# A change to a kernel

A Trainium2 kernel in Tile. Each change is traced through the code before it is run; then its result is given, and at the end why.

## The inputs

From the reference program:

~~~python
D_MODEL = 1024
BATCH = 1
SEQ = 512
DEPTH = 1
CTX_LEN = 256
GRID_W = 64
ATTN_HEADS = 8
ATTN_KV_HEADS = 2
ATTN_GROUP = ATTN_HEADS // ATTN_KV_HEADS
HEAD_DIM = 128
ROPE_AXIS_DIM = HEAD_DIM // 2
ROPE_THETA = 10000.0
Q_BLOCK = 128
GDN_HEADS = 8
GDN_DK = 128
GDN_DV = 128
GDN_CHUNK = 64
SHORT_CONV = 3
D_FF = 2816
FFN_CONV = 3
NORM_EPS = 1e-6
ATTN_Q_W = ATTN_HEADS * HEAD_DIM
ATTN_KV_W = ATTN_KV_HEADS * HEAD_DIM
GDN_QK_W = GDN_HEADS * GDN_DK
GDN_V_W = GDN_HEADS * GDN_DV
GDN_CONV_W = 2 * GDN_QK_W + GDN_V_W
IN_SPLITS = (ATTN_KV_W, ATTN_KV_W, GDN_CONV_W, 2 * GDN_HEADS, 2 * GDN_HEADS, ATTN_Q_W, GDN_V_W, 2 * D_MODEL)
CTX_COLS = 2 * ATTN_KV_W + GDN_CONV_W + 4 * GDN_HEADS
IN_COLS = CTX_COLS + ATTN_Q_W + GDN_V_W + 2 * D_MODEL
kernel_name = 'hybrid_gqa_gdn_convffn_prefix_block'
_drawn_inputs = setup_inputs
def setup_inputs(seed: int = 0) -> dict:
    key = jax.random.key(seed)
    ks = jax.random.split(key, 22)
    f32 = jnp.float32
    def dense(k, shape, fan_in, s=1.0):
        return s * (fan_in ** -0.5) * jax.random.normal(k, shape, f32)
    dt = jnp.exp(jax.random.uniform(ks[10], (DEPTH, 2, GDN_HEADS), f32,
                                    minval=math.log(1e-3), maxval=math.log(1e-1)))
    return {
        'x': jax.random.normal(ks[0], (BATCH, SEQ, D_MODEL), f32),
        'c': jax.random.normal(ks[1], (BATCH, D_MODEL), f32),
        'ctx': jax.random.normal(ks[2], (BATCH, CTX_LEN, D_MODEL), f32),
        'c_ctx': jax.random.normal(ks[3], (D_MODEL,), f32),
        'w_mod': dense(ks[4], (DEPTH, D_MODEL, 6 * D_MODEL), D_MODEL, 0.5),
        'b_mod': 0.02 * jax.random.normal(ks[5], (DEPTH, 6 * D_MODEL), f32),
        'w_in': dense(ks[6], (DEPTH, D_MODEL, IN_COLS), D_MODEL),
        'q_norm_w': 1.0 + 0.05 * jax.random.normal(ks[7], (DEPTH, HEAD_DIM), f32),
        'k_norm_w': 1.0 + 0.05 * jax.random.normal(ks[8], (DEPTH, HEAD_DIM), f32),
        'conv_qkv_w': dense(ks[9], (DEPTH, SHORT_CONV, GDN_CONV_W), SHORT_CONV),
        'a_log': jnp.log(jax.random.uniform(ks[11], (DEPTH, 2, GDN_HEADS), f32, minval=1.0, maxval=16.0)),
        'dt_bias': dt + jnp.log(-jnp.expm1(-dt)),
        'gdn_norm_w': 1.0 + 0.05 * jax.random.normal(ks[12], (DEPTH, GDN_DV), f32),
        'w_pa': dense(ks[13], (DEPTH, ATTN_Q_W, D_MODEL), ATTN_Q_W),
        'w_pd': dense(ks[14], (DEPTH, GDN_V_W, D_MODEL), GDN_V_W),
        'w_out': dense(ks[15], (DEPTH, D_MODEL, D_MODEL), D_MODEL),
        'w_up': dense(ks[16], (DEPTH, D_MODEL, 2 * D_FF), D_MODEL),
        'ffn_conv_w': dense(ks[17], (DEPTH, FFN_CONV, 2 * D_FF), FFN_CONV),
        'ffn_conv_b': 0.02 * jax.random.normal(ks[18], (DEPTH, 2 * D_FF), f32),
        'w_down': dense(ks[19], (DEPTH, D_FF, D_MODEL), D_FF),
        'final_norm_w': 1.0 + 0.05 * jax.random.normal(ks[20], (D_MODEL,), f32),
    }
def setup_inputs(seed=0):
    import zlib
    import numpy as np
    out = dict(_drawn_inputs(seed))
    spreads = {}
    factors = {'ctx': 5.821,
     'c_ctx': 3.131,
     'b_mod': 2.933,
     'q_norm_w': 8.0,
     'k_norm_w': 8.0,
     'gdn_norm_w': 8.0,
     'ffn_conv_b': 8.0}
    for name, (base, spread) in spreads.items():
        noise = np.random.default_rng([zlib.crc32(name.encode()), seed]).standard_normal(out[name].shape)
        drawn = base * np.exp(spread * noise) if base else spread * noise
        out[name] = jnp.asarray(drawn.astype(out[name].dtype))
    for name, factor in factors.items():
        out[name] = (out[name] * factor).astype(out[name].dtype)
    return out
~~~

## The kernel

This version passes the check below. Parts that the changes do not touch are left out, as marked.

~~~python
from contextlib import ExitStack
import concourse.bass as bass
import concourse.tile as tile
from concourse import mybir
F32 = mybir.dt.float32
F32R = mybir.dt.float32r
AF = mybir.ActivationFunctionType
ALU = mybir.AluOpType
AX = mybir.AxisListType
PSUM = bass.MemoryType.PSUM
DRAM = bass.MemoryType.DRAM
P = 128
D = 1024
KT = 8
NL = 512
NCX = 256
NA = NL + NCX
DFF = 2816
NFF = DFF // P
EPS = 1e-6
HD = 128
NH = 8
NP = 4
BIG = 1e30
NG, NX = 4, 1
NRM = "dve"
SOLVE = 2500000
POPS = (1, 3, 5, 7)
CHUNK, WK, W0, W1, RI, RS, RO = 1, 10, 76, 0, 3.0, 2.8, 2.0
RI0 = 2.4
NB = 6 - NX
# ... lines 32 to 45 stand in the diff
DAT = [(int(DA[i]), int(DA[i + 1])) for i in range(0, len(DA), 2)]
KPIN, LAG, FQ = 1, 3, 4
LPIN = 1
LORD = 'x0 x1 x2 w0 w1 h0 h1 w2 w3 w4 w5 w6 w7'
WB = 8
P0 = 1
GL = 4
UH = 3
OH = 3
D0, D1 = 4, 10
U0, U1 = 2, 5
RW = 10
AKP = 18
SPOOL = [int(c) for c in '123']
AP2 = 7
PIN = 1
RA = .6
F0, F1, F2, F3 = 3, 1, 1, 1
HCO, QO = 16, 16
AQ, AK, AM, AR = 24, 10, 32, 10
C_ID, C_ONE, C_MS, C_MI, C_TRI = 0, 128, 256, 512, 768
# ... lines 67 to 73 stand in the diff
    pinned = [False]
    class Ordered:
        def matmul(self, *a, **k):
            i = nc.tensor.matmul(*a, **k)
            return tc.keep_in_program_order(i) if pinned[0] else i
        def transpose(self, *a, **k):
            i = nc.tensor.transpose(*a, **k)
            return tc.keep_in_program_order(i) if pinned[0] else i
    T = Ordered()
    class Pairs(list):
        def __getitem__(self, i):
            if not isinstance(i, tuple):
                return list.__getitem__(self, i)
            return list.__getitem__(self, i[1] // 2)[:, i[1] % 2, i[2]]
    es = ExitStack()
    def dump(name, ap):
        if dbg is not None and name in dbg:
            SP.dma_start(dbg[name], ap)
# ... lines 92 to 98 left out
    def tt(out, a, b, op, eng=None):
        put((eng or V).tensor_tensor(out=out, in0=a, in1=b, op=op))
    def ts(out, a, s1, op0, s2=None, op1=None, eng=None):
        if op1 is None:
            (eng or V).tensor_scalar(out=out, in0=a, scalar1=s1, scalar2=None, op0=op0)
        else:
            (eng or V).tensor_scalar(out=out, in0=a, scalar1=s1, scalar2=s2, op0=op0, op1=op1)
    def stt(out, a, s, b, op0, op1):
        V.scalar_tensor_tensor(out=out, in0=a, scalar=s, in1=b, op0=op0, op1=op1)
    def act(out, a, f=AF.Copy, **kw):
        put(A.activation(out, a, f, **kw))
    def split(hi, lo, src):
        act(hi, src)
        tt(lo, src, hi, ALU.subtract)
    def mm3(ps, wh, wl, xh, xl, k, n):
        T.matmul(ps, wh, xh, start=(k == 0), stop=False)
        T.matmul(ps, wh, xl, start=False, stop=False)
        T.matmul(ps, wl, xh, start=False, stop=(k == n - 1))
    def mm(ps, a, b, start=True, stop=True):
        T.matmul(ps, a, b, start=start, stop=stop)
    with es:
        cp = es.enter_context(tc.tile_pool(name="cp", bufs=1))
        dp = es.enter_context(tc.tile_pool(name="dp", bufs=1, space=DRAM))
        ws = es.enter_context(tc.tile_pool(name="ws", bufs=2))
# ... lines 123 to 133 left out
        cr = es.enter_context(tc.tile_pool(name="cr", bufs=1, side="right"))
        cst = cr.tile([P, C_TRI], F32, name="cst")
        with sooner():
            SP.dma_start(cst[:, 0:C_MS], consts[:, 0:C_MS])
        ident = cst[:, C_ID:C_ID + 128]
        ones = cst[:, C_ONE:C_ONE + 128]
        msk_s = (cst[:, C_MS:C_MS + 128], cst[:, C_MS + 128:C_MS + 256])
        msk_i = (cst[:, C_MI:C_MI + 128], cst[:, C_MI + 128:C_MI + 256])
        cpad = cp.tile([P, S_END + 128], F32, name="col")
        col = cpad[:, 0:S_END]
        with sooner():
            SP.dma_start(col, cols)
        for o in (8, 32):
            ts(col[:, S_BMOD + o:S_BMOD + o + 8], col[:, S_BMOD + o:S_BMOD + o + 8], 1.0, ALU.add)
        mhalf = cp.tile([P, 32], F32, name="mhalf")
        V.memset(mhalf, -0.5)
        half6 = cpad[:, S_END:S_END + 6]
        G.memset(half6, 0.5)
        epss = {v: cpad[:, S_END + 6 + i:S_END + 7 + i] for i, v in enumerate((1.0, 4.0, 512.0))}
        for v, t in epss.items():
            G.memset(t, v * EPS)
        mod = cr.tile([P, 48], F32, name="mod")
        modc = cp.tile([P, 16], F32, name="modc")
        def rsqrt(out, a, s, eps):
            n = a.shape[1]
            ts(out, a, s, ALU.mult, eps, ALU.add)
            tt(out, out, mhalf[:, 0:n], ALU.pow, G)
# ... lines 161 to 163 left out
        def transpose(out, in_):
            T.transpose(out, in_, ident)
        def mbank():
            return mmp.tile([P, 512], F32, name="mb", tag="mm")
        def m2bank():
            return mmp2.tile([P, 512], F32, name="mc", tag="mc")
        def xbank():
            return xps.tile([P, 4, P], F32, name="xb", tag="x")
        flat = lambda t: t.rearrange("p a b -> p (a b)")
        def load_w(src, nk=KT, pool=None, bufs=OH, n=None):
            raw = ws.tile([P, 1024], F32, name="wraw", tag="wraw", bufs=2)
            hi = (pool or ws).tile([P, 1024], F32R, name="whi", tag="whi", bufs=bufs if pool else 3)
            lo = (pool or ws).tile([P, 1024], F32R, name="wlo", tag="wlo", bufs=bufs if pool else 3)
            n = n or nk * P
            with first() if pool is None else ExitStack():
                SP.dma_start(raw[:, 0:n], src)
                act(hi[:, 0:n], raw[:, 0:n])
                tt(lo[:, 0:n], raw[:, 0:n], hi[:, 0:n], ALU.subtract, G if pinned[0] and POOLW else V)
            return hi, lo
        def gemm(ps, w, xh, xl, k0=0, n=KT, tot=KT):
            hi, lo = w
            for k in range(n):
                ks = slice(k * P, k * P + P)
                mm3(ps, hi[:, ks], lo[:, ks], xh[:, k0 + k, :], xl[:, k0 + k, :], k0 + k, tot)
# ... lines 188 to 208 left out
        hxp = hx_es.enter_context(tc.tile_pool(name="hxp", bufs=1, side="right"))
        hxH = hxp.tile([P, KT, NL], F32R, name="hxH")
        hxL = Pairs()
        hx_pair = lambda dt: hxp.tile([P, 2, NL], dt, name="hxL", tag="hxL", bufs=KT // 2)
        st_es = ExitStack()
        stp = st_es.enter_context(tc.tile_pool(name="stp", bufs=1, side="right", reuse_waits="tile"))
        hc_es = ExitStack()
        hcp = hc_es.enter_context(tc.tile_pool(name="hcp", bufs=1, side="right"))
        hcH = hcp.tile([P, KT, NCX], F32R, name="hcH")
        hcL = Pairs()
        hc_pair = lambda dt: hcp.tile([P, 2, NCX], dt, name="hcL", tag="hcL", bufs=KT // 2)
        def cbuf():
            return stp.tile([P, NA], F32, name="co", tag="co", bufs=3)
        def gemm_steps(ps, w, xh, xl, n=KT, k0=0, tot=KT):
            hi, lo = w
# ... lines 224 to 242 left out
        def conv_proj(tile_idx, out, with_ctx):
# ... lines 244 to 246 left out
            t1 = stp.tile([P, NA], F32, name="t1", tag="t1", bufs=2)
# ... lines 248 to 254 left out
        def tokens(h, part, src):
# ... lines 256 to 260 left out
            def piece(c0, m):
                pb = xbank()
                for i in range(m):
                    transpose(pb[:, i, :], src[:, (c0 + i) * P:(c0 + i + 1) * P])
                with first():
                    if part == 1:
                        act(o[:, c0 * P:(c0 + m) * P], flat(pb)[:, 0:m * P])
                    if part != 2:
                        for i in range(m):
                            act(pb[:, i, :], pb[:, i, :], AF.Square, accum_out=kss[:, c0 + i:c0 + i + 1])
                    if part == 2:
                        for i in range(c0, c0 + m):
                            act(o[:, i * P:(i + 1) * P], pb[:, i - c0, :], AF.Copy, scale=hks[h][:, i:i + 1])
            def finish():
                with first():
                    if part != 0:
                        SP.dma_start((None, ktd, vtd)[part][h], o)
                    if part != 2:
                        rr, q = (rkq, rkk)[part][h], (128.0, 1.0)[part]
                        act(rr, kss[:, 0:n], AF.Identity, scale=q, bias=epss[4 * q])
                        tt(rr, rr, mhalf[:, 0:n], ALU.pow, G)
                    if part == 1:
                        act(hks[h], kss[:, 0:n], AF.Identity, scale=0.25, bias=epss[1.0])
                        tt(hks[h], hks[h], half6, ALU.pow, G)
# ... lines 285 to 290 left out
        def defer(fn, age):
            late.append((tick[0] + age, fn))
# ... lines 293 to 300 left out
        def head_out(h, part, o):
            if part != 2:
                SP.dma_start((qTd, kTd)[part][h], o[:, 0:(NL if part == 0 else NA)])
            defer(lambda: tokens(h, part, o), (AQ, age[0], age[0])[part])
        def z_proj(h):
            ps = mbank()
            yield from gemm_steps(ps, load_w(w_cm[24 + h]), hxH, hxL)
            with first():
                tz = stp.tile([P, 512], F32, name="tz", tag="t1", bufs=2)
                act(tz, ps, AF.Tanh, scale=0.5)
                o = cbuf()
                stt(o[:, 0:NL], tz, 1.0, ps, ALU.add, ALU.mult)
                SP.dma_start(szd[h], o[:, 0:NL])
        def gate_proj(c, pool=None):
            ps = mbank()
            yield from gemm_steps(ps, load_w(w_cm[32 + c]), hxH, hxL)
            with first():
                o = pool.tile([P, NL], F32, name="go", tag="gt", bufs=2) if pool else cbuf()
                act(o[:, 0:NL], ps, AF.Tanh, scale=0.5)
                SP.dma_start(tdr[c], o[:, 0:NL])
        def late_mods():
            cw = lmp[0].tile([P, D], F32, name="cw")
            ms = lmp[0].tile([P, 32], F32, name="ms")
            def row():
                return lmp[0].tile([P, D], F32, name="wl", tag="wl", bufs=2)
            SP.dma_start(cw, rows[R_C:R_END].partition_broadcast(P))
            th = row()
            act(th, cw, AF.Tanh, scale=0.5)
            stt(cw, th, 1.0, cw, ALU.add, ALU.mult)
            yield
            for j in range(24):
                wl = row()
                SP.dma_start(wl, w_mod2[j])
                tc.keep_in_program_order(V.scalar_tensor_tensor(out=wl, in0=wl, scalar=0.5, in1=cw, op0=ALU.mult, op1=ALU.mult,
                                                                accum_out=ms[:, j:j + 1]))
                if j % 8 == 7:
                    tt(mod[:, 9 + j:17 + j], ms[:, j - 7:j + 1], col[:, S_BMOD + 9 + j:S_BMOD + 17 + j], ALU.add)
                yield
        def gate_mods(pool, fs):
            two_rows = lambda: fs.tile([P, 2, D], F32, name="wl2", tag="ot")
            cw = pool.tile([P, D], F32, name="cw2")
            ms = pool.tile([P, 8], F32, name="ms2")
            SP.dma_start(cw, rows[R_C:R_END].partition_broadcast(P))
            th = two_rows()
            act(th[:, 0], cw, AF.Tanh, scale=0.5)
            stt(cw, th[:, 0], 1.0, cw, ALU.add, ALU.mult)
            yield
            for j in range(0, 8, 2):
                wl = two_rows()
                SP.dma_start(wl, w_mod2[24 + j:26 + j].rearrange("j p d -> p j d"))
                yield
                for i in range(2):
                    tc.keep_in_program_order(V.scalar_tensor_tensor(out=wl[:, i], in0=wl[:, i], scalar=0.5, in1=cw, op0=ALU.mult,
                                                                    op1=ALU.mult, accum_out=ms[:, j + i:j + i + 1]))
                yield
            tt(mod[:, 40:48], ms, col[:, S_BMOD + 40:S_BMOD + 48], ALU.add)
# ... lines 357 to 362 left out
        order = [(h + i % 2, part) for h in range(0, NH, 2) for i, part in enumerate((1, 1, 2, 2))]
# ... lines 364 to 371 left out
        with m1_es:
            m1 = m1_es.enter_context(tc.tile_pool(name="m1", bufs=1))
            mps = m1_es.enter_context(tc.tile_pool(name="mps", bufs=NB, space=PSUM))
            xs = []
            wms = []
            def ordered_load(out, in_):
                i = SP.dma_start(out, in_)
                if LPIN:
                    tc.keep_in_program_order(i)
            hw = []
            for op in LORD.split():
                i = int(op[1])
                with sooner():
                    if op[0] == "w":
                        wms.append(m1.tile([P, 4, 512], F32, name="wm", tag="in", bufs=WB))
                        ordered_load(wms[i], w_mod1[i // 2, i % 2])
                    elif op[0] == "h":
                        h, part = order[i]
# ... lines 390 to 406 stand in the diff
            cs32 = m1.tile([P, KT, 32], F32, name="cs32")
            G.memset(cs32, 0.0)
# ... lines 409 to 425 stand in the diff
                if k0 == 0:
                    mpm[nb] = mps.tile([P, 512], F32, name="pm", tag="pm", bufs=PMB)
                ps = mpm[nb]
                for k in range(k0, k1):
                    q = slice(32 * (k % 4), 32 * (k % 4) + 32)
                    mm(ps[q], cs32[:, k, :], wms[2 * nb + k // 4][:, k % 4, :], k < 4, k >= 4)
                if k1 == KT:
                    mrows[nb] = m1.tile([P, 512], F32, name="mrow", tag="mrow", bufs=2)
                    act(mrows[nb], ps)
            def mod_cols(nb, mrow):
                pst = xbank()[:, 0, 0:8].rearrange("p (a b) -> p a b", b=2)
                for i in range(4):
                    mm(pst[:, i, :], mrow[:, i * P:(i + 1) * P], sel)
                ks = slice(2 * nb, 2 * nb + 2)
# ... lines 440 to 486 stand in the diff
                for i in range(4 * n):
                    mm(pz, wz[:, 0:P], wz)
            def step(what, i):
                if what == "g":
                    with sooner():
                        gemv(i)
                elif what in "ab":
                    with sooner():
                        gemv(i, 0 if what == "a" else 4, 4 if what == "a" else KT)
                elif what == "m":
                    with sooner():
                        mod_cols(i, mrows[i])
# ... lines 499 to 507 stand in the diff
                elif what in "qr":
                    early_proj(i, slice(0, 1) if what == "q" else slice(1, NS))
                else:
                    early_proj(i)
            for op in ORD.split():
                step(op[0], int(op[1:]))
            pinned[0] = False
            for (h, part), (ps, pc) in zip(order[:NS], hps):
                o = cbuf()
                t1 = stp.tile([P, NA], F32, name="t1", tag="t1", bufs=2)
                conv_taps(t1, 8 * part + h, pc, 0, NCX)
                conv_taps(t1, 8 * part + h, ps, NCX, NL)
                conv_silu(o, t1, NA)
                head_out(h, part, o)
        dump("mod", mod)
        dump("modc", modc)
        v3 = lambda t: t.rearrange("p (a b) -> p a b", b=128)
        def decays(g1):
            rowt = g1.tile([P, 32], F32, name="rowt")
            SP.dma_start(rowt, rows[R_A:R_C].partition_broadcast(P))
            trt = g1.tile([P, 2, P], F32, name="trt")
            SP.dma_start(flat(trt), consts[:, C_TRI:C_COS])
# ... lines 530 to 534 left out
            s1 = g1.tile([P, 96], F32, name="s1")
            s2 = g1.tile([P, 96], F32, name="s2")
            pl = g1.tile([P, 96], F32, name="pl")
            v4 = lambda t: t.rearrange("p (d h c) -> p d h c", d=2, h=8)
            for d in range(2):
                act(v4(beta)[:, d], psc[:, :, d * 8:d * 8 + 8].rearrange("p c h -> p h c"), AF.Tanh, scale=0.5)
                tt(v4(da)[:, d], psc[:, :, 16 + d * 8:24 + d * 8].rearrange("p c h -> p h c"),
                   rowt[:, 16 + d * 8:24 + d * 8].unsqueeze(2).to_broadcast([P, 8, 6]), ALU.add)
            ts(beta, beta, 1.0, ALU.add, 0.5, ALU.mult)
            act(rowt[:, 0:16], rowt[:, 0:16], AF.Exp)
            act(e1, da, AF.Abs)
            act(e1, e1, AF.Exp, scale=-1.0)
            ts(s1, e1, 2.0, ALU.add)
            V.reciprocal(s1, s1)
            tt(s1, s1, e1, ALU.mult)
            tt(s2, s1, s1, ALU.mult)
            ts(pl, s2, 1.0 / 15, ALU.mult)
            for c in (13, 11, 9, 7, 5, 3):
                stt(pl, pl, 1.0 / c, s2, ALU.add, ALU.mult)
            stt(pl, pl, 1.0, s1, ALU.add, ALU.mult)
            ts(pl, pl, 2.0, ALU.mult)
            stt(da, da, 0.0, pl, ALU.max, ALU.add)
            for d in range(2):
                tt(v4(da)[:, d], v4(da)[:, d], rowt[:, d * 8:d * 8 + 8].unsqueeze(2).to_broadcast([P, 8, 6]), ALU.mult)
            ts(da, da, -1.0, ALU.mult)
# ... lines 560 to 563 left out
            mm(pg[:, 0:48], tri[0], da[:, 0:48])
            mm(pg[:, 48:96], tri[1], da[:, 48:96])
            mm(pg[:, 128:224], ones, da)
            V.tensor_copy(gam, pg[:, 0:96])
            ts(ngam, gam, -1.0, ALU.mult)
            act(eg, gam, AF.Exp)
            tt(kdec, pg[:, 128:224], gam, ALU.subtract)
# ... lines 571 to 573 left out
            pgt = xbank()[0:96, 0, :]
            T.transpose(pgt, gam, ident)
            gsb = g1.tile([96, P], F32, name="gsb")
            V.tensor_copy(gsb, pgt)
            SP.dma_start(gamdr, gsb)
        at_es = ExitStack()
        ap_ = at_es.enter_context(tc.tile_pool(name="ap", bufs=1))
        KH = ap_.tile([P, 2, NA], F32R, name="KH")
        KL = ap_.tile([P, 2, NA], F32R, name="KL")
# ... lines 583 to 585 left out
        QH = [ap_.tile([P, 2, NL], F32R, name=f"QH{i}") for i in range(4)]
        QL = [ap_.tile([P, 2, NL], F32R, name=f"QL{i}") for i in range(4)]
        kv_es = ExitStack()
        with kv_es:
            kvp = kv_es.enter_context(tc.tile_pool(name="kvp", bufs=1, reuse_waits="tile"))
            kps = kv_es.enter_context(tc.tile_pool(name="kps", bufs=1, space=PSUM, reuse_waits="tile"))
# ... lines 592 to 595 left out
            for (o, ti, r) in ((kA, 0, R_KW), (kB, 1, R_KS), (qA, 0, R_QW), (qB, 1, R_QS)):
                tt(v3(o), v3(tabs[:, ti, :]), wrow[:, r:r + 128].unsqueeze(1).to_broadcast([P, 4, 128]), ALU.mult, G if TG else V)
            def rope(out, src, ta, tb, tmp):
                tt(v3(out), v3(src), ta.unsqueeze(1).to_broadcast([P, 2, 128]), ALU.mult)
                b4 = tb.rearrange("p (a two f) -> p a two f", two=2, f=32)
                for hf in range(2):
                    for h in range(2):
                        s5 = src[:, h * 128:h * 128 + 128].rearrange("p (a two f) -> p a two f", two=2, f=32)
                        o5 = tmp[:, h * 128:h * 128 + 128].rearrange("p (a two f) -> p a two f", two=2, f=32)
                        tt(o5[:, :, hf, :], s5[:, :, 1 - hf, :], b4[:, :, hf, :], ALU.mult)
                tt(out, out, tmp, ALU.add)
            def columns(blk, t, qt, pt=None):
                if pt is None:
                    pt = kps.tile([P, 2, P], F32, name="pt", tag="pt", bufs=2)
                for j in range(2):
                    transpose(pt[:, j, :], qt[:, j * 128:j * 128 + 128])
                ts_ = slice(t * P, t * P + P)
                hi, lo = (KH, KL) if blk == 0 else (QH[blk - 2], QL[blk - 2])
                split(hi[:, :, ts_], lo[:, :, ts_], pt)
# ... lines 615 to 617 left out
            for blk in range(6):
                if blk == 1:
                    w2 = [load_w(w_av[:, 864 * i:864 * i + 288 * n], n=288 * n) for i, n in ((0, 3), (1, 3), (2, 2))]
                else:
                    w2 = [load_w(w_aq[max(blk - 1, 0), i], pool=kvp if blk == 5 else None, bufs=2) for i in range(2)]
                wk, wn = (3, 288) if blk == 1 else (4, 256)
                for t in range(6 if blk < 2 else 4):
                    pq = kps.tile([P, 288], F32, name="pq", tag="pq", bufs=NB - 2)[:, 0:wn]
                    tk = t if blk >= 2 else t - 2
                    xh, xl, tk = (hcH, hcL, t) if tk < 0 else (hxH, hxL, tk)
                    sl = slice(tk * P, tk * P + P)
                    for k in range(KT):
                        hi, lo = w2[k // wk]
                        wsl = slice((k % wk) * wn, (k % wk) * wn + wn)
                        T.matmul(pq, xh[:, k, sl], hi[:, wsl], start=(k == 0), stop=False)
                        T.matmul(pq, xl[:, k, sl], hi[:, wsl], start=False, stop=False)
                        T.matmul(pq, xh[:, k, sl], lo[:, wsl], start=False, stop=(k == KT - 1))
# ... lines 635 to 638 left out
                    if blk == 1:
                        split(VH[:, t, :], VL[:, t, :], pq[:, 0:256])
# ... lines 641 to 644 left out
                    if blk == 0:
                        ss = kvp.tile([P, 2], F32, name="kss", tag="kss", bufs=2)
                        rk = kvp.tile([P, 2], F32, name="rk", tag="rk", bufs=2)
                    else:
                        ss = qsc[blk - 2][:, 2 * t:2 * t + 2]
# ... lines 650 to 672 left out
        with at_es:
            at2 = at_es.enter_context(tc.tile_pool(name="at2", bufs=1, reuse_waits="tile"))
            aps = at_es.enter_context(tc.tile_pool(name="aps", bufs=1, space=PSUM, reuse_waits="tile"))
            def scores(h, t):
                sl = slice(t * P, t * P + P)
# ... lines 678 to 692 left out
            def probs(h, t, pm):
# ... lines 694 to 699 left out
                sl = slice((t % 2) * P, (t % 2) * P + P)
                for (k0, n) in ((0, 4), (4, 2)):
                    pt = abank()
# ... lines 703 to 719 left out
            def softmax(h, t, pS):
                mx = at2.tile([P, 4], F32, name="mx", tag="mx", bufs=4)
                pm = at2.tile([P, NA], F32, name="pm", tag="pm", bufs=3)
                sc = qsc[h // 2][:, 2 * t + h % 2:2 * t + h % 2 + 1]
# ... lines 724 to 731 left out
            def decays():
                NN = at2.tile([P, 6, P], F32, name="NN0")
# ... lines 734 to 799 left out
        gq = ge.enter_context(tc.tile_pool(name="gq", bufs=1, reuse_waits="tile"))
# ... lines 801 to 815 left out
        def gdn_prep(p, eng=G):
# ... lines 817 to 829 left out
            NN = gq.tile([P, 12, P], F32, name="NN", align_bytes=2048, tag="NN", bufs=2)
# ... lines 831 to 845 left out
        def gdn_solve(pre, eng):
            kT, gT, NN = pre
            for hh in range(2):
                for (c0, n) in ((0, 4), (4, 2)):
                    pb = gks.tile([P, 4, P], F32, name="pk", tag="pk")
                    for i in range(n):
                        sl = slice((c0 + i) * P, (c0 + i + 1) * P)
# ... lines 853 to 955 left out
        def gdn_scan(p, pre, seqs, nxt):
# ... lines 957 to 982 left out
            for st in range(6):
# ... lines 984 to 1012 left out
                for d in range(2):
                    c = seq[d][st]
                    if st < 5:
                        dk = gpool[0].tile([P, 2, P], F32, name="dk", tag="dk", bufs=2)
                        for hh in range(2):
                            kc = cidx(d, hh, c)
                            act(dk[:, hh, :], pds[d][:, hh, :], AF.Copy,
                                scale=kdec[:, kc:kc + 1])
# ... lines 1021 to 1063 left out
        def gdn_out(p):
            oacc = hold[p]
            oss = gpool[0].tile([P, 8], F32, name="oss", tag="oss", bufs=2)
            for i in range(8):
                junk = gpool[0].tile([P, 2, P], F32, name="gjunk", tag="dk", bufs=2)[:, 0, :]
# ... lines 1069 to 1092 left out
        def gsplit(h):
            if h % 2 == 0:
                if h < 4:
                    ts_ = [gq.tile([P, 32, 32], F32R, name="g_s", align_bytes=2048, tag="q4", bufs=3) for _ in range(2 if h == 0 else 1)]
                    if h == 2:
                        ts_.append(gq.tile([P, 12, P], F32R, name="g_n", align_bytes=2048, tag="NN", bufs=2))
# ... lines 1099 to 1106 left out
                for i in range(2):
                    lo = ts_[1][:, 512 * i:512 * i + 512] if h < 6 else ls[i]
# ... lines 1109 to 1124 left out
        def filler():
# ... lines 1126 to 1128 left out
            gpool.append(ge.enter_context(tc.tile_pool(name="gp", bufs=1, reuse_waits="tile")))
# ... lines 1130 to 1156 left out
            lmp.append(lm_es.enter_context(tc.tile_pool(name="lm", bufs=1, side="right", reuse_waits="tile")))
# ... lines 1158 to 1198 left out
        def paired(w, c, xs, finish, rate, most=NH):
# ... lines 1200 to 1229 left out
        weave(gdn_solve(pre, G if 0 in SPOOL else V), RK)
# ... lines 1231 to 1259 left out
        x1p = es.enter_context(tc.tile_pool(name="x1p", bufs=1, reuse_waits="tile"))
        x1 = [x1p.tile([P, NL], F32, name=f"x1_{c}") for c in range(KT)]
        for c in range(KT):
            SP.dma_start(x1[c], xT[:, c, :])
        with ExitStack() as fe:
            fs = fe.enter_context(tc.tile_pool(name="fs", bufs=1, reuse_waits="tile"))
            HT = NL // 2
# ... lines 1267 to 1270 left out
            def add_sq(c, i):
                sq = fs.tile([P, HT], F32, name="sq", tag="sq", bufs=2)
# ... lines 1273 to 1286 left out
            def token_rows(rc):
                pr = m2bank()[:, 0:HT]
                for t in range(2):
                    dg = fs.tile([P, P], F32, name="dg", tag="dg", bufs=2)
# ... lines 1291 to 1293 left out
            def normed(i, pr):
                for c in range(KT):
                    t = fs.tile([P, HT], F32, name="t2", tag="t2", bufs=3)
                    stt(t, x1[c][:, half(i)], mod[:, 32 + c:33 + c], pr, ALU.mult, ALU.mult)
                    act(h2H[:, c, half(i)], t, AF.Identity, bias=mod[:, 24 + c:25 + c])
                    stt(h2L[:, c, half(i)], t, mod[:, 24 + c:25 + c], h2H[:, c, half(i)], ALU.add, ALU.subtract)
            def out_proj(c, w, cols):
                po = m2bank()[:, cols]
                for k in range(KT):
                    ks = slice(k * P, k * P + P)
                    mm3(po, w[0][:, ks], w[1][:, ks], yt[0][:, k, cols], yt[1][:, k, cols], k, KT)
                with first():
                    stt(x1[c][:, cols], po, mod[:, 16 + c:17 + c], x1[c][:, cols], ALU.mult, ALU.add)
# ... lines 1307 to 1309 left out
            for c in range(KT - OH):
                out_proj(c, load_w(w_out[c]), slice(0, NL))
                for i in range(2):
                    add_sq(c, i)
            tail = list(range(KT - OH, KT))
            ws_ = [load_w(w_out[c], pool=wop) for c in tail]
            rc = pr = None
            for i in range(2):
                for j, (c, w) in enumerate(zip(tail, ws_)):
                    out_proj(c, w, half(i))
                    if i == 1 and j == 0:
                        with first():
                            rc = token_sums(0, sq)
# ... lines 1323 to 1327 left out
                sq = sqn
# ... lines 1329 to 1332 left out
            aH, aL = two(fp, NFF, 192, "a2")
            ups = [h * NFF + j for j in range(NFF) for h in range(2)]
            banks = {}
            def up(ci, w, cols, ks=range(KT)):
                if ci not in banks:
                    banks[ci] = m2bank()
                for k in ks:
                    sl = slice(k * P, k * P + P)
                    mm3(banks[ci][:, cols], w[0][:, sl], w[1][:, sl], h2H[:, k, cols], h2L[:, k, cols], k, KT)
            uu = []
            def up_finish(ci):
# ... lines 1344 to 1346 left out
                act(u, ps, AF.Identity, scale=fw[:, 1:2], bias=col[:, S_FB + ci:S_FB + ci + 1])
                stt(u[:, 1:NL], ps[:, 0:NL - 1], fw[:, 0:1], u[:, 1:NL], ALU.mult, ALU.add)
                stt(u[:, 0:NL - 1], ps[:, 1:NL], fw[:, 2:3], u[:, 0:NL - 1], ALU.mult, ALU.add)
                uu.append(u)
                if len(uu) == 2:
                    g_, v_ = uu
                    act(g_, g_, AF.Silu)
                    tt(g_, g_, v_, ALU.mult)
                    j = ci - NFF
                    split(aH[:, j, :], aL[:, j, :], g_)
                    uu.clear()
            ws_ = [load_w(w_up[ci]) for ci in ups[:UH]]
            for i in range(2):
                for k in range(KT):
                    for ci, w in zip(ups[:UH], ws_):
                        up(ci, w, half(i), (k,))
                    if i == 0 and k == U0:
                        with first():
                            rc = token_sums(1, sq)
# ... lines 1366 to 1371 left out
            for ci in ups[UH:]:
                up(ci, load_w(w_up[ci]), slice(0, NL))
# ... lines 1374 to 1376 left out
            for _ in gates:
# ... lines 1378 to 1381 left out
            def down(po, cols, ws_, at=lambda k: None):
                for (k0, n), w in zip(DK, ws_):
                    for k in range(n):
                        ks = slice(k * P, k * P + P)
                        mm3(po[:, cols], w[0][:, ks], w[1][:, ks], aH[:, k0 + k, cols], aL[:, k0 + k, cols], k0 + k, NFF)
                        at(k0 + k)
            def residual(c, i):
                h = half(i)
                with first():
                    stt(x1[c][:, h], po[:, h], mod[:, 40 + c:41 + c], x1[c][:, h], ALU.mult, ALU.add)
                    return add_sq(c, i)
            def emit(i, pr):
                h = half(i)
                ot = fs.tile([P, 2, D], F32, name="ot", tag="ot").rearrange("p a (b n) -> p (a b) n", n=HT)
                for j in (KT - 1, *range(KT - 1)):
                    if j == KT - 1:
                        stt(ot[:, j, :], x1[j][:, h], fnw(j), pr, ALU.mult, ALU.mult)
                    else:
                        tt(ot[:, j, :], x1[j][:, h], pr, ALU.mult)
                for (c0, n) in ((KT - 1, 1), (0, 3), (3, 2), (5, 2)):
                    SP.dma_start(outT[c0:c0 + n, :, h].rearrange("c p n -> p c n"), ot[:, c0:c0 + n, :])
            for c in range(KT):
                po = m2bank()
                ws_ = [load_w(w_down[c, :, k0 * P:(k0 + n) * P], n) for (k0, n) in DK]
                if c < KT - 1:
                    down(po, slice(0, NL), ws_)
                    for i in range(2):
                        residual(c, i)
                        act(x1[c][:, half(i)], x1[c][:, half(i)], AF.Copy, scale=fnw(c))
            pinned[0] = True
            down(po, half(0), ws_)
            sq = residual(KT - 1, 0)
            rc = []
            def first_half(k):
                with first():
                    if k == D0:
                        rc.append(token_sums(0, sq))
                    elif k == D1:
                        emit(0, token_rows(rc[0]))
            down(po, half(1), ws_, first_half)
            sq = residual(KT - 1, 1)
            emit(1, token_rows(token_sums(1, sq)))
            pinned[0] = False
_OUT = (KT, P, NL)
def _layout(i):
    import numpy as np
    f = lambda a: np.ascontiguousarray(a, dtype=None)
# ... lines 1429 to 1436 stand in the diff
    c = np.arange(P)[None, :]
    n = np.arange(NL)
    inv = (10000.0 ** (-np.arange(0, 64, 2, dtype=np.float32) / 64)).astype(np.float32)
    ang = np.concatenate([(n // 64).astype(np.float32)[:, None] * inv, (n % 64).astype(np.float32)[:, None] * inv], -1)
    ang = ang.reshape(NL, 2, 1, 32)
    cosT = np.broadcast_to(np.cos(ang), (NL, 2, 2, 32)).reshape(NL, 128)
    sinT = np.concatenate([-np.sin(ang), np.sin(ang)], 2).reshape(NL, 128)
    tk = lambda m: m.reshape(4, P, 128).transpose(1, 0, 2).reshape(P, 512)
    a["consts"] = f(np.concatenate([
        eye, np.ones((P, P)),
        np.where(c < s, 0.0, BIG), np.where(c > s, 0.0, BIG),
        np.where(c >= s, 0.0, -BIG), np.where(c <= s, 0.0, -BIG),
        (s <= c), (s >= c),
        tk(cosT), tk(sinT)], 1).astype(np.float32))
    colw = lambda v: np.asarray(v).reshape(-1, P).T
    tap = lambda w: np.asarray(w).reshape(3, -1, P).transpose(2, 1, 0).reshape(P, -1)
    cc = np.stack([np.asarray(i["c"])[0], np.asarray(i["c_ctx"])], 1).reshape(KT, P, 2).transpose(1, 0, 2).reshape(P, 16)
    a["cols"] = f(np.concatenate([
        colw(i["b_mod"][0]), tap(i["conv_qkv_w"][0]), tap(i["ffn_conv_w"][0]), colw(i["ffn_conv_b"][0]),
        colw(i["gdn_norm_w"][0]), colw(i["final_norm_w"]), cc], 1))
    sw = lambda w: np.asarray(w).reshape(2, 2, 32)[:, ::-1].reshape(128)
    qw, kw = np.asarray(i["q_norm_w"])[0], np.asarray(i["k_norm_w"])[0]
    a["rows"] = f(np.concatenate([qw, sw(qw), kw, sw(kw), np.asarray(i["a_log"])[0].reshape(-1),
                                  np.asarray(i["dt_bias"])[0].reshape(-1), np.asarray(i["c"])[0]]))
    wm = np.asarray(i["w_mod"])[0]
    a["w_mod1"] = f(wm[:, :2048].reshape(2, 4, P, 2, 4, 256).transpose(4, 0, 2, 1, 3, 5).reshape(4, 2, P, 4, 512))
    a["w_mod2"] = f(wm[:, 2048:].T.reshape(32, P, D))
    wi = np.asarray(i["w_in"])[0]
    cm = lambda w, nk=KT: f(w.reshape(nk, P, -1, P).transpose(2, 1, 0, 3).reshape(-1, P, nk * P))
    wv = np.concatenate([wi[:, 256:512], wi[:, 3584:3616]], 1)
    a["w_av"] = f(wv.reshape(KT, P, 288).transpose(1, 0, 2).reshape(P, KT * 288))
    wq = np.concatenate([wi[:, 0:256], wi[:, 3616:4640]], 1)
    a["w_aq"] = f(wq.reshape(2, 4, P, 5, 256).transpose(3, 0, 2, 1, 4).reshape(5, 2, P, 1024))
    a["w_cm"] = cm(np.concatenate([wi[:, 512:3584], wi[:, 4640:]], 1))
    for k in ("w_pa", "w_pd", "w_out", "w_up"):
# ... lines 1472 to 1478 stand in the diff
    import concourse.bacc as bacc
    from concourse.bass_utils import run_bass_kernel_spmd
    arrays = _layout(inputs)
    nc = bacc.Bacc("TRN2", target_bir_lowering=False, num_devices=1)
    feed, args = {}, []
    for name in _ORDER:
        arr = arrays[name]
        feed[f"in_{name}_dram"] = arr
        args.append(nc.dram_tensor(f"in_{name}_dram", arr.shape, mybir.dt.from_np(arr.dtype), kind="ExternalInput").ap())
    out = nc.dram_tensor("out_0_dram", _OUT, F32, kind="ExternalOutput").ap()
    with tile.TileContext(nc, schedule_with_timeline_sim=True) as tc:
        hybrid_layer_body(tc, *args, out)
    r = run_bass_kernel_spmd(nc, [feed], core_ids=[0])
    got = r.results[0]["out_0_dram"]
    return np.ascontiguousarray(got.reshape(D, NL).T)[None]
~~~

## The check

Each version is built for the chip and then run in the instruction-level simulator with its race detector on. The run must end, and the outputs must be finite and agree with the reference within bounds. A version can fail by a data race, a semaphore race, a deadlock, NaN or inf, wrong values, a read of memory that it has not written, or a refusal by the build. The simulator fills memory that was never written with NaN and refuses most reads of bytes that still belong to an earlier tile. Tile gives a tile its slot at its first write; tiles of one tag take their slots in the order in which the code first writes them, while other ready work may be reordered; a deadlock over slots is found when the kernel is built. The race detector takes semaphore waits and drains, with what follows from them, as order. Queue order serves between TensorE's matmuls and transposes, except in the row-tile case below; on another engine it does not order a compute instruction's write after an earlier compute instruction's read, whatever the distance. It also counts as data races, when nothing orders them, two engines on one PSUM bank and 32-partition quadrant, reads included; two matmuls from different row tiles of one tiling mode into one bank and quadrant; and two Pool instructions in which different Q7 cores both read or both write the same 16 partitions, the cores being counted from each operand's start partition. A wait on an engine's compute instruction covers its earlier compute instructions. Most reads of SBUF or PSUM bytes last written under another tensor's name are refused, padding included.

## Change 1, to the kernel above

~~~diff
--- before.py
+++ after.py
@@ -32,14 +32,13 @@
 POOLW = 0
 ND, D0U = 4, 6
 KV = 10
-ORD = 'd4 x0 x1 x2 x3 x4 x5 x6 x7 a0 x8 x9 x10 x11 b0 d1 m0 y0 a1 p0 b1 p1 m1 y1 a2 b2 p2 m2 y2 p3 a3 b3 p4 m3 y3 p5 p6 p7'
+ORD = 'd5 s0 d1 t0 s1 d2 s2 d1 t1 c0 a0 b0 c1 m0 y0 d2 p0 a1 p1 b1 m1 y1 a2 d2 p2 b2 q3 m2 y2 r3 a3 b3 p4 q5 m3 y3 r5 p6 p7'
 RK = 1.0
 HB = 2
 WS = [1.0, 1.0, 1.0]
 WY = [2.0, 2.4, 0.8, 0.8, 1.0, 2.4]
 TG = 1
 PMB = 1
-XV, YV = 4, 0
 NS = 2
 MPA, MPD = .25, .14
 DA = '203242'
@@ -67,7 +66,7 @@
 C_COS, C_SIN, C_END = 1024, 1536, 2048
 S_BMOD, S_CW, S_FW, S_FB, S_GNW, S_FNW, S_C, S_END = 0, 48, 120, 252, 296, 297, 305, 321
 R_QW, R_QS, R_KW, R_KS, R_A, R_DT, R_C, R_END = 0, 128, 256, 384, 512, 528, 544, 1568
-def hybrid_layer_body(tc, x, ctxt, xT, consts, cols, rows, w_mod1, w_mod2, w_av, w_aq, w_cm, w_pa, w_pd, w_out,
+def hybrid_layer_body(tc, ctxt, xT, consts, cols, rows, w_mod1, w_mod2, w_av, w_aq, w_cm, w_pa, w_pd, w_out,
                       w_up, w_down, outT, dbg=None):
     nc = tc.nc
     V, A, G, SP = nc.vector, nc.scalar, nc.gpsimd, nc.sync
@@ -390,17 +389,18 @@
                         raw = ws.tile([P, 1024], F32, name="wraw", tag="wraw", bufs=2)
                         ordered_load(raw, w_cm[8 * part + h])
                     else:
-                        xs.append(m1.tile([P, 2, D], F32, name="xs", tag="in", bufs=WB))
-                        ordered_load(xs[i], x[:, 2 * i - 2:2 * i, :] if i else ctxt)
+                        xs.append(m1.tile([P, 2 * D], F32, name="xs", tag="in", bufs=WB))
+                        ordered_load(xs[i], xT[:, 4 * i - 4:4 * i, :].rearrange("p a b -> p (a b)") if i else ctxt)
                 if op[0] == "h":
                     with first():
                         hi, lo = (m1.tile([P, 1024], F32R, name=n, tag=n, bufs=NS) for n in ("whi", "wlo"))
-                        split(hi, lo, raw)
+                        for c in (slice(0, 2 * P), slice(2 * P, 8 * P)):
+                            split(hi[:, c], lo[:, c], raw[:, c])
                         hw.append((hi, lo))
             with sooner():
                 ordered_load(tabs.rearrange("p a b -> p (a b)"), consts[:, C_COS:C_END])
                 ordered_load(wrow, rows[0:512].partition_broadcast(P))
-            SP.dma_start(cst[:, C_MS:C_TRI], consts[:, C_MS:C_TRI])
+                ordered_load(cst[:, C_MS:C_TRI], consts[:, C_MS:C_TRI])
             cs = m1.tile([P, 16], F32, name="cs")
             act(cs, col[:, S_C:S_C + 16], AF.Tanh, scale=0.5)
             stt(cs, cs, 1.0, col[:, S_C:S_C + 16], ALU.add, ALU.mult)
@@ -409,17 +409,15 @@
             ts(cs32[:, :, 0:2], cs.rearrange("p (k two) -> p k two", two=2), 0.5, ALU.mult)
             sel = m1.tile([P, 2], F32, name="sel")
             V.tensor_reduce(out=sel, in_=ident.rearrange("p (b c) -> p c b", c=32)[:, 0:2, :], axis=AX.X, op=ALU.add)
-            ss = m1.tile([P, 6], F32, name="ss")
             rs = m1.tile([P, 6], F32, name="rs")
+            sqx, sqc = hxH[:, :, :].bitcast(F32), hcH[:, :, :].bitcast(F32)
+            halves = (sqc, sqx[:, 0:4, :], sqx[:, 4:8, :])
             for i in range(3):
-                junk = [hxH[:, k:k + 2, :].rearrange("p a b -> p (a b)") for k in (6, 2)]
-                act(junk[0], xs[i][:, 0, :], AF.Square, accum_out=ss[:, 2 * i:2 * i + 1])
-                V.scalar_tensor_tensor(out=junk[1], in0=xs[i][:, 1, :], scalar=1.0, in1=xs[i][:, 1, :], op0=ALU.mult, op1=ALU.mult,
-                                       accum_out=ss[:, 2 * i + 1:2 * i + 2])
-                sl = slice(2 * i, 2 * i + 2)
-                rsqrt(rs[:, sl], ss[:, sl], 1.0 / D, EPS)
-                for t in range(2):
-                    ts(xs[i][:, t, :], xs[i][:, t, :], rs[:, 2 * i + t:2 * i + t + 1], ALU.mult)
+                sq = flat(halves[i])
+                act(sq[:, 0:D], xs[i][:, 0:D], AF.Square)
+                tt(sq[:, D:2 * D], xs[i][:, D:2 * D], xs[i][:, D:2 * D], ALU.mult)
+            xk = [[xs[0][:, k * NCX:(k + 1) * NCX] for k in range(KT)],
+                  [xs[1 + k // 4][:, (k % 4) * NL:(k % 4 + 1) * NL] for k in range(KT)]]
             m2 = lambda t, o: t[:, o:o + 16].rearrange("p (s k) -> p s k", s=2)
             wsl = lambda k: slice(k * P, k * P + P)
             def gemv(nb, k0=0, k1=KT):
@@ -440,47 +438,57 @@
                 p4 = pst.rearrange("p (s k) r -> p s k r", s=2)
                 for j, md in enumerate((mod, modc)):
                     tt(m2(md, 0)[:, :, ks], p4[:, :, :, j], m2(col, S_BMOD)[:, :, ks], ALU.add)
-            sides = ((hxH, hxL, mod, hx_pair), (hcH, hcL, modc, hc_pair))
-            stash = [[pair(F32) for _ in range(KT // 2)] for pair in (hx_pair, hc_pair)]
             hcp.tile([P, HCO], F32, name="hco")
-            def x_cols(j):
-                i, kp = j // 4, j % 4
-                dst = stash[1][kp] if i == 0 else stash[0][kp][:, :, 256 * i - 256:256 * i]
-                pt = mps.tile([P, 2, 256], F32, name="pt", tag="pt", bufs=NB - PMB - NS)
-                for a in range(2):
-                    for t in range(2):
-                        transpose(pt[:, a, t * P:(t + 1) * P], xs[i][:, t, wsl(2 * kp + a)])
-                if j % 2 or j < XV:
-                    act(dst, pt)
-                else:
-                    V.tensor_copy(dst, pt)
+            sums, spread = [None] * 2, [None] * 2
+            def sq_sums(i):
+                j = min(i, 1)
+                n = (NCX, NL)[j]
+                if i < 2:
+                    sums[j] = mps.tile([P, 512], F32, name="pm", tag="pm", bufs=PMB)
+                for k in range(KT) if i == 0 else range(4 * i - 4, 4 * i):
+                    q = slice(32 * (k % 4), 32 * (k % 4) + 32)
+                    mm(sums[j][q, 0:n], ones[:, 0:32], (sqc, sqx)[j][:, k, :], k < 4, k >= 4)
+                if i != 1:
+                    sc = m1.tile([P, 512], F32, name="sc", tag="mrow", bufs=2)
+                    act(sc[:, 0:n], sums[j][:, 0:n])
+                    sums[j] = sc
+            def rms_cols(j):
+                pst = xbank()
+                for t in range((2, 4)[j]):
+                    mm(pst[:, t, 0:2], sums[j][:, t * P:(t + 1) * P], ones[:, 0:2])
+                sl = slice(2 * j, 2 * j + (2, 4)[j])
+                rsqrt(rs[:, sl], pst[:, 0:(2, 4)[j], 0], 1.0 / (32 * D), EPS)
+            def rms_spread(j):
+                spread[j] = mps.tile([P, 512], F32, name="pt", tag="pt", bufs=NB - PMB - NS)
+                for t in range((2, 4)[j]):
+                    dg = m1.tile([P, P], F32, name="dg", tag="dg", bufs=2)
+                    ts(dg, ident, rs[:, 2 * j + t:2 * j + t + 1], ALU.mult)
+                    mm(spread[j][:, t * P:(t + 1) * P], ones, dg)
             def modulate(kp):
-                for (hh, hl, md, pair), st in zip(sides, stash):
+                for j, (hh, hl, md, pair) in ((1, (hxH, hxL, mod, hx_pair)), (0, (hcH, hcL, modc, hc_pair))):
                     n = hh.shape[2]
-                    hfs = []
+                    hl.append(pair(F32R))
                     for a in range(2):
                         k = 2 * kp + a
                         hf = m1.tile([P, n], F32, name="hf", tag="hf%d" % n, bufs=HB)
-                        if n == NL or YV:
-                            ts(hf, st[kp][:, a, :], md[:, 8 + k:9 + k], ALU.mult, md[:, k:k + 1], ALU.add,
-                               G if YV == 2 and n < NL else V)
-                        else:
-                            act(hf, st[kp][:, a, :], AF.Identity, scale=md[:, 8 + k:9 + k], bias=md[:, k:k + 1])
-                        hfs.append(hf)
-                    hl.append(pair(F32R))
-                    for a in range(2):
-                        split(hh[:, 2 * kp + a, :], hl[kp][:, a, :], hfs[a])
+                        stt(hf, xk[j][k], md[:, 8 + k:9 + k], spread[j][:, 0:n], ALU.mult, ALU.mult)
+                        act(hh[:, k, :], hf, AF.Identity, bias=md[:, k:k + 1])
+                        stt(hl[kp][:, a, :], hf, md[:, k:k + 1], hh[:, k, :], ALU.add, ALU.subtract)
             hps = []
             def early_proj(k, heads=slice(0, NS)):
                 if not hps:
                     for _ in range(NS):
                         hps.append((mbank(), mps.tile([P, NCX], F32, name="pc", tag="pc", bufs=NS)))
-                for (ps, pc), (hi, lo) in list(zip(hps, hw))[heads]:
-                    mm3(pc, hi[:, wsl(k)], lo[:, wsl(k)], hcH[:, k, :], hcL[:, k, :], k, KT)
-                    mm3(ps, hi[:, wsl(k)], lo[:, wsl(k)], hxH[:, k, :], hxL[:, k, :], k, KT)
+                some = list(zip(hps, hw))[heads]
+                for i, (xh, xl) in enumerate(((hxH, hxL), (hcH, hcL))):
+                    for pp, (hi, lo) in some:
+                        mm(pp[i], hi[:, wsl(k)], xh[:, k, :], k == 0, False)
+                        mm(pp[i], lo[:, wsl(k)], xh[:, k, :], False, False)
+                    for pp, (hi, lo) in some:
+                        mm(pp[i], hi[:, wsl(k)], xl[:, k, :], False, k == KT - 1)
             pinned[0] = True
             mrows, mpm = {}, {}
-            wz = hxH[:, 5, :]
+            wz = m1.tile([P, NL], F32R, name="wz")
             V.memset(wz.bitcast(F32), 0.0)
             def warm(n):
                 pz = mps.tile([P, 512], F32, name="pt", tag="pt", bufs=NB - PMB - NS)
@@ -499,9 +507,9 @@
                 elif what == "d":
                     with sooner():
                         warm(i)
-                elif what == "x":
+                elif what in "stc":
                     with sooner():
-                        x_cols(i)
+                        {"s": sq_sums, "t": rms_cols, "c": rms_spread}[what](i)
                 elif what == "y":
                     with first():
                         modulate(i)
@@ -1429,8 +1437,7 @@
     a = {}
     x = np.asarray(i["x"])[0]
     cx = np.asarray(i["ctx"])[0]
-    a["x"] = f(x.reshape(4, P, D).transpose(1, 0, 2))
-    a["ctxt"] = f(cx.reshape(2, P, D).transpose(1, 0, 2))
+    a["ctxt"] = f(cx.T.reshape(KT, P, NCX).transpose(1, 0, 2).reshape(P, KT * NCX))
     a["xT"] = f(x.T.reshape(KT, P, NL).transpose(1, 0, 2))
     eye = np.eye(P, dtype=np.float32)
     s = np.arange(P)[:, None]
@@ -1472,7 +1479,7 @@
         a[k] = cm(np.asarray(i[k])[0])
     a["w_down"] = cm(np.asarray(i["w_down"])[0], NFF)
     return a
-_ORDER = ["x", "ctxt", "xT", "consts", "cols", "rows", "w_mod1", "w_mod2", "w_av", "w_aq", "w_cm", "w_pa", "w_pd",
+_ORDER = ["ctxt", "xT", "consts", "cols", "rows", "w_mod1", "w_mod2", "w_av", "w_aq", "w_cm", "w_pa", "w_pd",
           "w_out", "w_up", "w_down"]
 def kernel(**inputs):
     import numpy as np
~~~

### Trace

1. The hunks, in order.
 - `ORD` is replaced: the `x` steps go, and `s`, `t`, `c`, `q`, `r` and several `d` steps come in. `XV, YV` goes.
 - The body signature and `_ORDER` lose `x`; `ctxt` becomes feature-major `[P, KT*NCX]`.
 - Loads: `xs` becomes `[P, 2*D]`, still tag `in` with `WB` = 8 slots. The `split` of `raw` goes in two column ranges. The mask load becomes ordered.
 - Statistics: squares go into `hxH`/`hcH` viewed as F32; `ss` goes; `xk` slices `xs`.
 - `x_cols` and `stash` go. `sq_sums` (tags `pm`, `mrow`), `rms_cols` (`xbank`) and `rms_spread` (tags `pt`, `dg`) come in. `modulate` reads `xk` and `spread`.
 - `early_proj` reorders its products; `wz` gets its own tile; `step` dispatches `s`, `t`, `c`.
 - `_layout` drops `x` and transposes `ctx`.

2. Layout and shapes. `ctxt` is `cx.T.reshape(KT, P, NCX).transpose(1, 0, 2).reshape(P, KT*NCX)`, that is 128 x 2048, and `xs[0]` is `[P, 2048]`. For i = 1, `xT[:, 0:4, :]` flattens to 4*512 = 2048; for i = 2, `xT[:, 4:8, :]`. `xk[0][k]` takes columns 256k to 256k+255 of `xs[0]`; `xk[1][7]` takes columns 1536 to 2047 of `xs[2]`. Signature, `_ORDER` and `_layout` keys agree. These shapes hold.

3. Squares. `halves[i]` is `[P, 8, 256]` or `[P, 4, 512]`, flat 2048. ScalarE writes columns 0 to 1023, VectorE 1024 to 2047. Does `sq_sums` read unwritten bytes? `sqc[:, k, :]` for k = 0..7 and `sqx[:, k, :]` for k = 0..7 are all covered, through the same tiles. The later write `act(hh[:, k, :], ...)` in `modulate` replaces squares that the matmuls have read; it is a tracked write after read on the same tile. That closes the unwritten-read and overwrite questions.

4. `sq_sums` banks. For i = 0: one `pm` tile, k = 0..7, output partitions 32*(k%4), `start` at k < 4, `stop` at k >= 4. The Trainium skill's PSUM page says that `first_mm` clears bits for the bank within the written quadrants only, so four starts in four quadrants keep apart. The stationary operand spans all 128 rows, so these are column tiles, not row tiles. i = 1 opens a new `pm` tile, needing the single slot freed by `act(sc[:, 0:n], sums[j][:, 0:n])` of i = 0, which comes earlier and needs nothing later. i = 2 ends the sums and evacuates. Good.

5. `rms_cols` scale. Contracting `sums` against `ones` adds 128 partitions. Each quadrant's 32 rows carry the same partial sum, so the total is 32 times the sum of squares, and `1.0 / (32 * D)` gives the mean. `rs[:, 0:2]` and `rs[:, 2:6]` are both filled. `rsqrt` reads PSUM on VectorE; its `pow` on GpSimd touches SBUF only. Closed.

6. `rms_spread`. `ones.T @ diag(rs)` gives `rs` per token on every partition. `spread[0]` fills columns 0 to 255, `spread[1]` 0 to 511, and `modulate` reads `spread[j][:, 0:n]` with n = 256 or 512. In `stt(hf, xk, scalar, spread)` only one tensor input is in PSUM, which is legal for VectorE. The values come out right.

7. Tag `in`. There are 3 `xs` plus 8 `wms` tiles on 8 slots. `xs[0]` is now read up to `y3`, where it used to be freed after the column steps. Can w5, the ninth tile, ever get a slot? After `a0`/`b0` the tiles w0 and w1 are free, and after `a1`/`b1` w2 and w3. If any free slot serves, w5 to w7 take those; only a strict rotation onto `xs[0]` would block. The scheduler allocates slots from a free pool, so this need not stop.

8. Tag `pt`. The slot count is `NB - PMB - NS`, with `NB = 6 - NX` = 5, `PMB` = 1, `NS` = 2: two slots. Users are `warm` (`pz = mps.tile(... tag="pt" ...)`) and now `rms_spread`. The order from `ORD` is
 - 1: `d5`, 2: `d1`, 3: `d2`, 4: `d1`, each only matmuls into `pz`, with no later reader;
 - 5: `c0`, `spread[0]`;
 - 6: `c1`, `spread[1]`;
 - 7: `d2`, following `m0 y0`;
 - 8: `d2`, following `a2`.

 Tiles 1 to 4 are freed as soon as their matmuls end, so tiles 5 and 6 get the two slots.

9. Does tile 7 find a slot? Tiles 5 and 6 have readers in `modulate`: `stt(hf, xk[j][k], md[:, 8 + k:9 + k], spread[j][:, 0:n], ...)` for both j in every call. Calls are `y0`, `y1`, `y2`, `y3`, so each spread tile is released only after `modulate(3)`. At the `d2` that follows `y0`, three calls are still to come in program order. Both slots are held, whichever rotation or free-pool rule applies, so the first `mm(pz, ...)` of that `d2` must wait for `y3`.

10. Could `y3` run ahead of that `d2`? `modulate(3)` needs `md[:, 8+k]` and `md[:, k]` for k = 6, 7, written by `mod_cols(3, ...)` in `m3`. That reads `mrows[3]`, produced by `gemv` steps `a3`, `b3`. All are matmuls through `mm`, that is `T.matmul`. `pinned[0] = True` is set before the `ORD` loop and cleared only after it, so each goes through `tc.keep_in_program_order(i)`. In `ORD`, `a1`, `b1`, `m1`, ..., `a3`, `b3`, `m3` all come after this `d2`. TensorE therefore may not issue them before it.

11. Closing the loop: `d2` waits for release of `spread[0]` or `spread[1]`; that waits for `y3`; that waits for `m3`; that stands behind `d2` on the pinned TensorE order. Could another bank be lent? `pm` and `pc` are other tags with their own bufs; `warm` names `pt`. Could `y0`'s reads suffice for release? A tile's release depends on all its accessors, `y3` included. The cycle stands on every schedule.

12. Remaining places. `wz` is 2 KiB and `dg` 2 x 512 bytes in `m1`; `ss` goes, so growth is small. In `early_proj`, per k each bank still starts at k == 0 on its first matmul and stops at k == 7 on its last; `q3`/`r3` and `q5`/`r5` together cover both heads. The `mrow` tag: two `sc` tiles are last read at `t0` and `t1`, before `a0`. The ordered mask load has its own destination columns. None of these adds a fault.

13. Weighing: arithmetic, shapes and the `pm` sharing hold. The possible `in` slot trouble is not certain. The `pt` cycle is certain, and a slot cycle shows while the kernel is built, before any value exists. The forecast is a deadlock at the `d2` after `y0`.

Verdict before the run: it deadlocks (chance of passing: 4 in 100).

### Result

The version deadlocked.

~~~text
DeadlockException: Deadlock detected!
Tile wm_255 (needed by I-256, InstDMACopy from kernel.py::377) is waiting for a slot of tag 'in' of pool 'm1' (bufs=8); all of that tag's slots are held by wm_245, wm_247, wm_249, wm_251, wm_253, xs_219, xs_221, xs_223.
Tile pt_408 (needed by I-409, InstMatmult from kernel.py::76) is waiting for a slot of tag 'pt' (without tag= or offset=, a tile's tag is its name) of pool 'mps' (bufs=2); all of that tag's slots are held by pt_352, pt_370.
Tile whi_961 (needed by I-964, InstActivation from kernel.py::108) is waiting for a slot of tag 'whi' (without tag= or offset=, a tile's tag is its name) of pool 'ws' (bufs=3); all of that tag's slots are held by whi_694, whi_700, whi_955.
Tile wraw_1145 (needed by I-1148, InstDMACopy from kernel.py::178) is waiting for a slot of tag 'wraw' (without tag= or offset=, a tile's tag is its name) of pool 'ws' (bufs=2); all of that tag's slots are held by wraw_960, wraw_966.
If the tiles on a line above must be live at the same time, raise bufs= for their tag or give some of them another tag.
  line 1496, in kernel: with tile.TileContext(nc, schedule_with_timeline_sim=True) as tc:
~~~

## Why change 1 failed

Another version passed the same check. Against the failing version:

~~~diff
--- before.py
+++ after.py
@@ -32,7 +32,7 @@
 POOLW = 0
 ND, D0U = 4, 6
 KV = 10
-ORD = 'd5 s0 d1 t0 s1 d2 s2 d1 t1 c0 a0 b0 c1 m0 y0 d2 p0 a1 p1 b1 m1 y1 a2 d2 p2 b2 q3 m2 y2 r3 a3 b3 p4 q5 m3 y3 r5 p6 p7'
+ORD = 'd5 s0 d1 t0 s1 d2 s2 d1 t1 c0 a0 b0 c1 m0 y0 d2 p0 a1 p1 b1 m1 y1 d2 a2 p2 b2 q3 m2 y2 r3 a3 b3 p4 q5 m3 y3 r5 p6 p7'
 RK = 1.0
 HB = 2
 WS = [1.0, 1.0, 1.0]
@@ -410,12 +410,15 @@
             sel = m1.tile([P, 2], F32, name="sel")
             V.tensor_reduce(out=sel, in_=ident.rearrange("p (b c) -> p c b", c=32)[:, 0:2, :], axis=AX.X, op=ALU.add)
             rs = m1.tile([P, 6], F32, name="rs")
-            sqx, sqc = hxH[:, :, :].bitcast(F32), hcH[:, :, :].bitcast(F32)
-            halves = (sqc, sqx[:, 0:4, :], sqx[:, 4:8, :])
+            sqs = [[pair(F32) for _ in range(KT // 2)] for pair in (hc_pair, hx_pair)]
             for i in range(3):
-                sq = flat(halves[i])
-                act(sq[:, 0:D], xs[i][:, 0:D], AF.Square)
-                tt(sq[:, D:2 * D], xs[i][:, D:2 * D], xs[i][:, D:2 * D], ALU.mult)
+                x4 = xs[i].rearrange("p (h n) -> p h n", h=(4, 2, 2)[i])
+                for h in range((4, 2, 2)[i]):
+                    sq = flat(sqs[min(i, 1)][h + max(2 * i - 2, 0)])
+                    if h % 2 == 0:
+                        act(sq, x4[:, h, :], AF.Square)
+                    else:
+                        tt(sq, x4[:, h, :], x4[:, h, :], ALU.mult)
             xk = [[xs[0][:, k * NCX:(k + 1) * NCX] for k in range(KT)],
                   [xs[1 + k // 4][:, (k % 4) * NL:(k % 4 + 1) * NL] for k in range(KT)]]
             m2 = lambda t, o: t[:, o:o + 16].rearrange("p (s k) -> p s k", s=2)
@@ -447,7 +450,7 @@
                     sums[j] = mps.tile([P, 512], F32, name="pm", tag="pm", bufs=PMB)
                 for k in range(KT) if i == 0 else range(4 * i - 4, 4 * i):
                     q = slice(32 * (k % 4), 32 * (k % 4) + 32)
-                    mm(sums[j][q, 0:n], ones[:, 0:32], (sqc, sqx)[j][:, k, :], k < 4, k >= 4)
+                    mm(sums[j][q, 0:n], ones[:, 0:32], sqs[j][k // 2][:, k % 2, :], k < 4, k >= 4)
                 if i != 1:
                     sc = m1.tile([P, 512], F32, name="sc", tag="mrow", bufs=2)
                     act(sc[:, 0:n], sums[j][:, 0:n])
@@ -491,7 +494,10 @@
             wz = m1.tile([P, NL], F32R, name="wz")
             V.memset(wz.bitcast(F32), 0.0)
             def warm(n):
-                pz = mps.tile([P, 512], F32, name="pt", tag="pt", bufs=NB - PMB - NS)
+                if spread[0] is None:
+                    pz = mps.tile([P, 512], F32, name="pt", tag="pt", bufs=NB - PMB - NS)
+                else:
+                    pz = mps.tile([P, 512], F32, name="pm", tag="pm", bufs=PMB)
                 for i in range(4 * n):
                     mm(pz, wz[:, 0:P], wz)
             def step(what, i):
~~~

`rms_spread` takes both slots of tag `pt` (`NB - PMB - NS` = 5 - 1 - 2 = 2). Its two tiles are read by `stt(hf, xk[j][k], md[:, 8 + k:9 + k], spread[j][:, 0:n], ...)` in every `modulate`, so neither is released before `y3`. The `d2` after `y0` opens a third `pt` tile in `warm`.

Counting tiles and instructions gives pt_352 as `c0`'s tile, pt_370 as `c1`'s and pt_408 as that `d2`'s, with I-409 its first matmul. `y3` needs `m3`, hence `a1` through `b3`. All are TensorE work that `tc.keep_in_program_order(i)` places behind I-409, so the cycle closes. The rule comes from the code, and the message names the holders.

The wm line follows from it. By the same count wm_255 is w7, and w2 to w6 plus three `xs` fill the eight slots; w2 and w3 wait for `a1` and `b1`. The whi and wraw lines are likely downstream too.

The repair makes `warm` take `pm` once `spread[0]` exists, a real cure. `d2 a2` replaces `a2 d2` because `PMB` is 1: with `a2` first, `mpm[2]` would hold `pm` until `b2`, again behind `d2` (not run).

On a chip. The build stops while the instructions are being ordered, so no program exists and nothing reaches a chip.

The trace in hindsight. Steps 8 to 11 decide it, and the ids confirm them: pt_352, pt_370 and pt_408 are the fifth, sixth and seventh users of the tag. The result settles step 7's doubt. Free slots were handed out, since w5 and w6 took those of w0 and w1, and w7 stalled only because w2 and w3 are read by `a1` and `b1`, behind the blocked `d2`. That line is a consequence, as the step's "need not stop" allowed. The whi and wraw lines, which the trace did not foresee, likely follow as well. Steps 7 and 9 leaned on the builder's slot handling without naming a printed line, and the message bears them out. No second fault was named.

To carry over. When a change puts a long-lived tile in a tag that a scratch tile shares, count the slots, find the last reader of each holder, and check whether an in-order engine reaches that reader only after the next user of the tag.
